# A change to a kernel

A Trainium2 kernel in Tile. Each change is traced through the code before it is run; then its result is given, and at the end why.

## The inputs

From the reference program:

~~~python
D_MODEL = 1024
BATCH = 1
SEQ = 1024
DEPTH = 1
DEC_BATCH = 8
DEC_SEQ = 4
PAST_LEN = 2048
PAGE_SIZE = 128
N_HEADS = 8
HEAD_DIM = 64
N_KV = 2
HPG = N_HEADS // N_KV
CMP_STRIDE = 16
CMP_LEN = 2 * CMP_STRIDE
SLC_BLOCK = 64
SLC_TOPK = 16
WINDOW = 512
Q_BLOCK = 128
SSM_WIDTH = D_MODEL // 2
SSM_GROUP = 16
N_SSM_GROUPS = SSM_WIDTH // SSM_GROUP
SSM_STATE = 64
N_MEM = 256
MEM_HEADS = 4
MEM_HEAD_DIM = 128
MEM_WIDTH = MEM_HEADS * MEM_HEAD_DIM
D_FF = 4 * D_MODEL
NSA_WIDTH = N_HEADS * HEAD_DIM
KV_WIDTH = N_KV * HEAD_DIM
MIX_WIDTH = NSA_WIDTH + SSM_WIDTH + MEM_WIDTH
OFF_KV = NSA_WIDTH
OFF_GN = OFF_KV + 6 * KV_WIDTH
OFF_U = OFF_GN + 3 * N_HEADS
OFF_MQ = OFF_U + SSM_WIDTH
OFF_GB = OFF_MQ + MEM_WIDTH
IN_WIDTH = OFF_GB + MIX_WIDTH
EPS = 1e-6
NEG_INF = -1e30
FORCED_SCORE = 1e9
kernel_name = 'hybrid_nsa_s5_memory_decode_step'
~~~

The reference program's inputs, by name, type and shape:

~~~text
x_prompt: float32 [1, 1024, 1024]
x_sample: float32 [8, 4, 1024]
cache_cmp_kv: float32 [1, 160, 128, 2, 2, 64]
cache_slc_kv: float32 [1, 160, 128, 2, 2, 64]
cache_win_kv: float32 [1, 8, 512, 2, 2, 64]
state_ssm_re: float32 [1, 8, 32, 64]
state_ssm_im: float32 [1, 8, 32, 64]
cache_mem_kv: float32 [1, 8, 256, 2, 4, 128]
page_table: int32 [8, 16]
mem_prompt: float32 [1, 256, 1024]
norm1_g: float32 [1, 1024]
w_in: float32 [1, 1024, 3864]
cmp_pe: float32 [1, 2, 32, 64]
cmp_w1: float32 [1, 2, 32, 64, 64]
cmp_w2: float32 [1, 2, 64, 64]
ssm_a_re: float32 [1, 32, 64]
ssm_a_im: float32 [1, 32, 64]
ssm_log_dt: float32 [1, 32]
ssm_b_re: float32 [1, 32, 64, 16]
ssm_b_im: float32 [1, 32, 64, 16]
ssm_c_re: float32 [1, 32, 16, 64]
ssm_c_im: float32 [1, 32, 16, 64]
ssm_d: float32 [1, 32, 16]
w_glu: float32 [1, 512, 512]
b_glu: float32 [1, 512]
mem_norm_g: float32 [1, 1024]
w_mem_kv: float32 [1, 1024, 1024]
w_o: float32 [1, 1536, 1024]
norm2_g: float32 [1, 1024]
w_ff1: float32 [1, 1024, 4096]
w_ff2: float32 [1, 4096, 1024]
final_norm_g: float32 [1024]
~~~

## The kernel

This version passes the check below. Parts that the changes do not touch are left out, as marked.

~~~python
import math
from contextlib import ExitStack
import numpy as np
import concourse.bass as bass
import concourse.tile as tile
from concourse import mybir
F32 = mybir.dt.float32
R32 = mybir.dt.float32r
BF16 = mybir.dt.bfloat16
I32 = mybir.dt.int32
U32 = mybir.dt.uint32
AF = mybir.ActivationFunctionType
ALU = mybir.AluOpType
AX = mybir.AxisListType
PSUM = bass.MemoryType.PSUM
DRAM = bass.MemoryType.DRAM
D = 1024
NP = 1024
NS = 32
NT = NP + NS
KT = D // 128
# ... lines 22 to 24 left out
def consts():
# ... lines 26 to 41 left out
    augq = np.zeros((64, 1032))
# ... lines 43 to 56 left out
    kn = 2048 + np.arange(4)[None, :]
    kc = 16 * np.arange(128)[None, :] + 31
    bias = lambda kk, bad: np.where(bad, NEG, sl * (kk - tp))
    c["sbias"] = np.concatenate([bias(key, False), bias(kn, kn > tp), bias(kn, kn > tp), bias(kw, kw < tp - 512),
                                 bias(kc, kc > tp)], axis=1)
    tri = (np.arange(30)[None, :] < np.arange(30)[:, None]).astype(np.float32).reshape(1, 900)
    same = (r[:, None] // 4 == r[None, :] // 4)
    m16 = np.where((r % 32) < 16, (r % 32) // 4, -1)
    c["srow"] = np.concatenate([same, hd[:, None] == np.arange(8), g_r[:, None] == np.arange(2),
                                m16[:, None] == np.arange(4), (r % 8)[:, None], np.tile(tri, (128, 1))], axis=1)
    tok = np.arange(32)
    et = np.zeros((32, 2, 128))
    for q in range(2):
        et[:, q] = (tok[:, None] // 4 == (r // 32 + 4 * q)[None, :]) & (tok[:, None] % 4 == t_r[None, :])
    c["etok"] = et.reshape(32, 256)
# ... lines 72 to 82 stand in the diff
            nc.scalar.activation(hi, src, AF.Copy)
        elif e_hi == "dve":
            nc.vector.tensor_copy(hi, src)
        else:
            nc.gpsimd.tensor_copy(hi, src)
        eng = nc.gpsimd if e_lo == "pool" else nc.vector
        eng.tensor_tensor(lo, src, hi.bitcast(F32), op=ALU.subtract)
    def mm3(self, ps, ahi, alo, bhi, blo, start, stop):
        mm = self.nc.tensor.matmul
        mm(ps, ahi, bhi, start=start, stop=False)
        mm(ps, ahi, blo, start=False, stop=False)
# ... lines 94 to 100 stand in the diff
        self.s_gn = dt("s_gn", [NT, 24])
# ... lines 102 to 116 stand in the diff
        self.in_proj()
        if self.stop == "in":
            return
# ... lines 120 to 122 left out
        self.upool.close()
        self.nsa_prompt()
        self.sample()
        self.ckpool.close()
# ... lines 127 to 129 left out
    def norm(self, t, ss, rstd, tmp, junk, r):
        nc = self.nc
        nc.scalar.activation(junk, t, AF.Square, accum_out=ss)
        nc.vector.tensor_scalar(ss, ss, 1.0 / D, EPS, op0=ALU.mult, op1=ALU.add)
        nc.scalar.activation(rstd, ss, AF.Sqrt)
        nc.vector.reciprocal(rstd, rstd)
        nc.vector.scalar_tensor_tensor(tmp, rstd, rstd, ss, op0=ALU.mult, op1=ALU.mult)
        nc.vector.tensor_scalar(tmp, tmp, -0.5, 1.5, op0=ALU.mult, op1=ALU.add)
        nc.vector.tensor_tensor(rstd, rstd, tmp, op=ALU.mult)
        nc.vector.tensor_scalar(t, t, rstd, None, op0=ALU.mult)
    def rows(self, name, dtype=F32):
# ... lines 141 to 148 stand in the diff
            hlo = pool.tile([128, KT, NT], R32, name="hlo")
            xs = A["x_sample"].rearrange("b t d -> (b t) d")
            ss = pool.tile([128, 9], F32, name="ss")
            rstd = pool.tile([128, 9], F32, name="rstd")
            tmp = pool.tile([128, 9], F32, name="tmp")
            for grp in ([0, 1, 2, 3], [4, 5, 6, 7, 8]):
                xt = {}
                for i in grp:
                    r = 128 if i < 8 else NS
                    t = self.rows(f"x{i}")
                    nc.sync.dma_start(t[:r, :D], A["x_prompt"][0, i * 128:(i + 1) * 128] if i < 8 else xs)
                    xt[i] = t
                    sq = self.rows(f"sq{i}")
                    self.norm(t[:r, :D], ss[:r, i:i + 1], rstd[:r, i:i + 1], tmp[:r, i:i + 1], sq[:r, :D], r)
# ... lines 163 to 176 left out
            def wload(c0, n):
                raw = pool.tile([128, KT, 280], F32, name="wraw", tag="wraw", bufs=2)
                hi = pool.tile([128, KT, 280], R32, name="whi", tag="whi", bufs=2)
# ... lines 180 to 186 left out
            for ci in range(5):
# ... lines 188 to 190 left out
                for i in range(9):
                    r = 128 if i < 8 else NS
                    tk = slice(i * 128, i * 128 + r)
# ... lines 194 to 196 left out
                    st = pool.tile([128, 280], F32, name="st", tag="st", bufs=4)
# ... lines 198 to 217 left out
            for ci in range(2):
                c0 = 1304 + ci * 256
                whi, wlo = wload(c0, 256)
                for j in range(9):
                    ps = psp.tile([128, 512], F32, name="pso", tag="pso", bufs=6)
                    if j < 8:
                        tk = slice(j, NP, 8)
                        r = 128
                    else:
                        tk = slice(NP, NT)
# ... lines 228 to 232 left out
                    else:
                        st = pool.tile([128, 280], F32, name="st", tag="st", bufs=4)
# ... lines 235 to 237 left out
            for ci in range(8):
                c0 = 1816 + ci * 256
                whi, wlo = wload(c0, 256)
                for m in range(2):
                    f = ci * 2 + m
                    if f >= 4:
                        row = self.rows(f"gb{f - 4}")
                        self.gb.append(row)
                    for o, n in CHUNKS:
# ... lines 247 to 250 left out
                        if f < 4:
                            st = pool.tile([128, 352], F32, name="st2", tag="st2", bufs=3)
                            nc.vector.tensor_copy(st, ps[:, :n])
                            nc.sync.dma_start(self.s_mq[f][:, o:o + n], st)
                        else:
# ... lines 256 to 263 stand in the diff
            mlo = pool.tile([128, KT, 256], R32, name="mlo")
            st3 = pool.tile([128, 3, 2], F32, name="st3")
            mt = []
            for i in range(2):
                t = pool.tile([128, D], F32, name="memx", tag="memx", bufs=2)
                nc.sync.dma_start(t, A["mem_prompt"][0, i * 128:(i + 1) * 128])
                j = pool.tile([128, D], F32, name="memj", tag="memj", bufs=1)
                self.norm(t, st3[:, 0, i:i + 1], st3[:, 1, i:i + 1], st3[:, 2, i:i + 1], j, 128)
                mt.append(t)
            for k in range(KT):
                ps = psp.tile([128, 512], F32, name="mpt", tag="mpt", bufs=2)
                for i in range(2):
                    nc.tensor.transpose(ps[:, i * 128:(i + 1) * 128], mt[i][:, k * 128:(k + 1) * 128], self.ident)
                nc.scalar.activation(mhi[:, k], ps[:, :256], AF.Copy, scale=gm[:, k:k + 1])
# ... lines 278 to 280 left out
            for ci in range(4):
                raw = pool.tile([128, KT, 256], F32, name="mraw", tag="mraw", bufs=2)
                hi = pool.tile([128, KT, 256], R32, name="mwhi", tag="mwhi", bufs=2)
# ... lines 284 to 289 left out
                for i in range(2):
                    ps = psp.tile([128, 512], F32, name="mpt", tag="mpt", bufs=2)
                    for k in range(KT):
                        tk = slice(i * 128, i * 128 + 128)
# ... lines 294 to 306 left out
            for jg in range(2):
                for h in range(4):
# ... lines 309 to 315 left out
                    S = psp.tile([128, 4, 256], F32, name="mS", tag="mS", bufs=2)
                    for j in range(4):
                        tk = slice(j * 128, j * 128 + 128)
# ... lines 319 to 321 left out
                    P = pool.tile([128, 4, 256], F32, name="mP", tag="mP", bufs=2)
# ... lines 323 to 327 left out
                    O = psp.tile([128, 512], F32, name="mO", tag="mO", bufs=2)
                    for i in range(2):
                        T = psp.tile([128, 512], F32, name="mpt", tag="mpt", bufs=2)
                        for j in range(4):
                            nc.tensor.transpose(T[:, j * 128:(j + 1) * 128], P[:, j, i * 128:(i + 1) * 128], self.ident)
                        PT = pool.tile([128, 512], F32, name="mPT", tag="mPT", bufs=2)
# ... lines 334 to 341 left out
        nc, A = self.nc, self.A
# ... lines 343 to 372 left out
    def compress(self, pool, psp, W, xc, nch, emit):
# ... lines 374 to 377 left out
        for kv in range(2):
            for g in range(2):
# ... lines 380 to 386 left out
                for l4 in range(8 * n // 512 if n >= 64 else 1):
                    per = 512 // n
                    T = psp.tile([128, 512], F32, name="cps", tag="cps", bufs=4)
# ... lines 390 to 403 left out
                nc.scalar.activation(his[:, :n], ps[64:128, :n], AF.Copy)
# ... lines 405 to 410 left out
    def compress_all(self):
        nc, tc, A = self.nc, self.tc, self.A
        ts = nc.vector.tensor_scalar
        self.CK = self.ckp_.tile([128, 8, 128], F32, name="CK")
        self.CV = self.ckp_.tile([128, 8, 128], F32, name="CV")
        self.ckp = self.ckp_.tile([128, 2, 64], F32, name="ckp")
        self.cvp = self.ckp_.tile([64, 128], F32, name="cvp")
# ... lines 418 to 424 stand in the diff
            nc.sync.dma_start(e16, A["c_e16"])
            pm = pool.tile([128, 1], F32, name="pm")
# ... lines 427 to 434 left out
            W = self.cmp_weights(pool, psp)
            ccmp = A["cache_cmp_kv"].rearrange("a (c l) f -> (a c) (l f)", l=16)
            for pr in range(4):
# ... lines 438 to 444 left out
                def emit(kv, g, G, pr=pr):
# ... lines 446 to 450 left out
                    else:
                        ps = pst()
                        for i in range(2):
                            nc.tensor.matmul(ps[:127, i * 64:(i + 1) * 64], G[:, i], W[2][:, 1, 0], start=True, stop=True)
                        nc.scalar.activation(self.CV[:127, pr * 2:pr * 2 + 2, g * 64:(g + 1) * 64],
                                             ps[:127, :128].rearrange("p (b d) -> p b d", b=2), AF.Copy)
                self.compress(pool, psp, W, xc, 128, emit)
            xc = pool.tile([128, 16, 2, 2, 64], F32, name="xc", tag="xc", bufs=2)
            nc.sync.dma_start(xc[:64].rearrange("n l k g d -> n (l k g d)"), self.s_kv[0][0:NP].rearrange("(n l) f -> n (l f)", l=16))
            def emit(kv, g, G):
                ps = pst()
                if kv == 0:
                    nc.tensor.matmul(ps[:, :63], W[2][:, 0].rearrange("e a d -> e (a d)"), G[:, 0], start=True, stop=True)
                    nc.vector.tensor_copy(self.ckp[:, g, 0:63], ps[:, :63])
                else:
                    nc.tensor.matmul(ps[:63, :64], G[:, 0], W[2][:, 1, 0], start=True, stop=True)
                    nc.vector.tensor_copy(self.cvp[:63, g * 64:(g + 1) * 64], ps[:63, :64])
# ... lines 468 to 474 stand in the diff
            nc.vector.tensor_copy(mkb, mk[:, :376])
            idb = pool.tile([128, 128], BF16, name="idb")
            nc.vector.tensor_copy(idb, self.ident)
            augq = pool.tile([128, 1032], F32, name="augq")
            nc.sync.dma_start(augq[64:128], A["c_augq"])
            KA = [[pool.tile([128, 1088], R32, name=f"KA{b}{g}") for g in range(2)] for b in range(2)]
            KB = [[pool.tile([128, 1088], R32, name=f"KB{b}{g}") for g in range(2)] for b in range(2)]
            V = [pool.tile([128, 8, 128], F32, name=f"V{b}") for b in range(2)]
# ... lines 483 to 489 stand in the diff
                    nc.gpsimd.tensor_copy(KB[0][g][64:128], augk[64:128])
                    nc.gpsimd.tensor_copy(KB[1][g][64:128, 0:1024], augk[64:128, 64:1088])
                    nc.gpsimd.tensor_copy(KB[1][g][64:128, 1024:1088], augk[64:128, 0:64])
                def stack(ps, n, dsts):
                    hi = kp.tile([128, 512], R32, name="khi", tag="khi", bufs=2)
                    nc.scalar.activation(hi[:, :n], ps[:, :n], AF.Copy)
                    for ka, kb in dsts:
                        nc.vector.tensor_tensor(ka[64:128], ps[64:128, :n], hi[64:128, :n].bitcast(F32), op=ALU.subtract)
                        nc.gpsimd.tensor_copy(ka[0:64], hi[0:64, :n].bitcast(F32))
                        nc.gpsimd.tensor_copy(kb[0:64], hi[0:64, :n].bitcast(F32))
                for b in range(2):
                    kd = kp.tile([128, 8, 2, 2, 64], F32, name="kd", tag="kd", bufs=1)
                    src = self.s_kv[1 + b][0:NP, 0:128].rearrange("(j p) (g d) -> p j g d", p=128, g=2)
                    for dd in range(2):
                        for g in range(2):
                            nc.sync.dma_start(kd[:, :, g, dd], src[:, :, g])
                    for g in range(2):
                        for hf in range(2):
                            ps = psp.tile([128, 512], F32, name="kps", tag="kps", bufs=2)
                            for a in range(4):
                                nc.tensor.transpose(ps[:, a * 128:(a + 1) * 128], kd[:, hf * 4 + a, g].rearrange("p a d -> p (a d)"), self.ident)
                            o = (64 if b == 0 else 0) + hf * 512
# ... lines 512 to 589 stand in the diff
                if br == 0 and j == 0:
# ... lines 591 to 615 stand in the diff
        tt(t1, ar, br, op=ALU.mult)
        tt(t2, ai, bi, op=ALU.mult)
        tt(orr, t1, t2, op=ALU.subtract)
        tt(t1, ar, bi, op=ALU.mult)
        tt(t2, ai, br, op=ALU.mult)
        tt(oi, t1, t2, op=ALU.add)
# ... lines 622 to 632 stand in the diff
                    self.split(yhi[:, k], ylo[:, k], yT[:, k], e_lo="dve")
                raw = sp.tile([128, 4, 512], F32, name="graw")
                whi = sp.tile([128, 4, 512], R32, name="gwhi")
                wlo = sp.tile([128, 4, 512], R32, name="gwlo")
# ... lines 637 to 641 left out
                for m in range(4):
                    ms = slice(m * 128, m * 128 + 128)
                    for o, n in CHUNKS:
                        ps = psp.tile([128, 512], F32, name="gps", tag="gps", bufs=6)
                        for k in range(4):
                            self.mm3(ps[:, :n], whi[:, k, ms], wlo[:, k, ms], yhi[:, k, o:o + n], ylo[:, k, o:o + n], k == 0, k == 3)
                        sg = sp.tile([128, 352], F32, name="sg", tag="sg", bufs=3)
                        nc.scalar.activation(sg, ps[:, :n], AF.Sigmoid, bias=bg[:, m:m + 1])
                        gr = self.gb[4 + m][:, o:o + n]
                        nc.gpsimd.tensor_tensor(sg, sg, yT[:, m, o:o + n], op=ALU.mult)
                        tt(gr, sg, gr, op=ALU.mult)
    def ssm_core(self, sp, psp, yT):
        nc, A = self.nc, self.A
        tt, ts, stt = nc.vector.tensor_tensor, nc.vector.tensor_scalar, nc.vector.scalar_tensor_tensor
        ident = self.ident
# ... lines 657 to 723 left out
        t1, t2 = t16("t1"), t16("t2")
# ... lines 725 to 735 left out
        tt(t1, ar, ar, op=ALU.mult)
        tt(t2, ai, ai, op=ALU.mult)
        tt(den, t1, t2, op=ALU.add)
        nc.vector.reciprocal(den, den)
        ts(am1, abr, -1.0, None, op0=ALU.add)
        tt(t1, am1, ar, op=ALU.mult)
        tt(t2, abi, ai, op=ALU.mult)
        tt(fr, t1, t2, op=ALU.add)
        tt(fr, fr, den, op=ALU.mult)
        tt(t1, abi, ar, op=ALU.mult)
        tt(t2, am1, ai, op=ALU.mult)
        tt(fi, t1, t2, op=ALU.subtract)
# ... lines 748 to 773 left out
        for i, n in enumerate(("ssm_c_re", "ssm_c_im")):
# ... lines 775 to 780 left out
            pv = pt.rearrange("p (g r c) -> p g r c", r=2, c=16)
# ... lines 782 to 810 left out
        GPH = 8
        for hf in range(2):
# ... lines 813 to 860 left out
            T = sp.tile([128, 2 * GPH, 128], F32, name="Tt", tag="Tt")
# ... lines 862 to 880 left out
            GT = sp.tile([128, 2, GPH, 128], F32, name="GT", tag="BA")
# ... lines 882 to 899 left out
            W = GT
# ... lines 901 to 957 left out
        for i, n in enumerate(("re", "im")):
            pt = pst()
            nc.tensor.transpose(pt[:16, 0:128], HF[:, i], ident)
# ... lines 961 to 964 left out
            nc.tensor.transpose(pt[:, 0:128], HS[:, i].rearrange("p b g -> p (b g)"), ident)
# ... lines 966 to 968 left out
    def sample(self):
        nc, tc, A = self.nc, self.tc, self.A
# ... lines 971 to 977 stand in the diff
            nc.sync.dma_start(sb, A["c_sbias"])
            sr = pool.tile([128, 1043], F32, name="sr")
# ... lines 980 to 983 left out
            idx, CK, CV = self.idx, self.CK, self.CV
            qs = pool.tile([32, 512], F32, name="qs")
            nc.sync.dma_start(qs, self.s_q[NP:NT])
# ... lines 987 to 989 left out
            for i in range(4):
                nc.tensor.transpose(pt[:, i * 32:(i + 1) * 32], qs[:, i * 128:(i + 1) * 128], ident[:32, :32])
# ... lines 992 to 1016 left out
            for Q in range(2):
# ... lines 1018 to 1071 left out
                cm = pool.tile([128, 2, 30, 30], F32, name="cm", tag="cm", bufs=1)
# ... lines 1073 to 1086 left out
                O = psp.tile([128, 512], F32, name="O", tag="sO", bufs=1)
                units = [("s", lg) for lg in range(4)] + [("w", 0), ("c", 0)]
                first = True
                for kind, lg in units:
                    pt = pst()
                    PT = pool.tile([128, 512], F32, name="PTs", tag="PTs", bufs=2)
# ... lines 1093 to 1123 left out
                pv = pt[:64, 0:128].rearrange("p (b g t h) -> p b g t h", g=2, t=4, h=4)
                for hd in range(8):
                    g, h = hd // 4, hd % 4
                    gr = self.gb[hd // 2][(hd % 2) * 64:(hd % 2) * 64 + 64, c0:c0 + 16].rearrange("p (b t) -> p b t", t=4)
# ... lines 1128 to 1155 left out
                PT = pool.tile([128, 512], F32, name="PTs", tag="PTs", bufs=2)
                nc.vector.tensor_copy(PT[:, :256], pt[:, :256])
                O = psp.tile([128, 512], F32, name="O", tag="sO", bufs=1)
# ... lines 1159 to 1163 left out
                ts(os_, O[:, 0:128], mm_[:, 0:1], None, op0=ALU.mult)
                for h in range(1, 4):
                    stt(os_, O[:, h * 128:(h + 1) * 128], mm_[:, h:h + 1], os_, op0=ALU.mult, op1=ALU.add)
                pt = pst()
                nc.tensor.transpose(pt[:, 0:128], os_, ident)
                pv = pt[:, 0:128].rearrange("p (b x) -> p b x", b=4)
                for h in range(4):
                    gr = self.gb[8 + h][:, c0:c0 + 16].rearrange("p (b t) -> p b t", t=4)
                    tt(gr, pv[:, :, h * 4:h * 4 + 4], gr, op=ALU.mult)
    def tail(self):
        nc, tc, A = self.nc, self.tc, self.A
        tt, ts, stt = nc.vector.tensor_tensor, nc.vector.tensor_scalar, nc.vector.scalar_tensor_tensor
        ident = self.ident
        xsv = A["x_sample"].rearrange("b t d -> (b t) d")
# ... lines 1178 to 1184 stand in the diff
                    l = pool.tile([128, NT], R32, name=f"mxl{k}")
                    self.split(h, l, self.gb[k], e_lo="dve")
# ... lines 1187 to 1193 stand in the diff
                nc.sync.dma_start(gg[:, :KT], A["norm2_g"][0].rearrange("(k p) -> p k", p=128), allow_slow_non_contiguous=True)
                gf = rp.tile([128, D], F32, name="gf")
                nc.sync.dma_start(gf, A["final_norm_g"].rearrange("(o d) -> o d", o=1).to_broadcast([128, D]))
                for m in range(KT):
                    mc = slice(m * 128, m * 128 + 128)
                    raw = pool.tile([128, 12, 128], F32, name="oraw", tag="oraw", bufs=2)
                    hi = pool.tile([128, 12, 128], R32, name="ohi", tag="ohi", bufs=2)
                    lo = pool.tile([128, 12, 128], R32, name="olo", tag="olo", bufs=2)
                    nc.sync.dma_start(raw, A["w_o"][0][:, mc].rearrange("(k p) c -> p k c", p=128))
                    self.split(hi, lo, raw)
# ... lines 1204 to 1206 left out
                    for i0 in (0, 4, 8):
                        pt = psp.tile([128, 512], F32, name="xps", tag="xps", bufs=2)
                        for i in range(i0, min(i0 + 4, 9)):
                            nc.tensor.transpose(pt[:, (i - i0) * 128:(i - i0) * 128 + rows(i)], xr[:rows(i), i], ident[:rows(i), :rows(i)])
                        n = 512 if i0 < 8 else NS
                        nc.scalar.activation(acc[:, m, i0 * 128:i0 * 128 + n], pt[:, :n], AF.Copy)
                    for o, n in CHUNKS:
                        ps = psp.tile([128, 512], F32, name="ops", tag="ops", bufs=6)
# ... lines 1215 to 1221 stand in the diff
                nc.vector.memset(ones, 1.0)
                for o, n in CHUNKS:
                    cs = slice(o, o + n)
                    ps = psp.tile([128, 512], F32, name="fps", tag="fps", bufs=8)
                    for k in range(KT):
                        nc.scalar.activation(hhi[:, k, cs], acc[:, k, cs], AF.Copy, scale=gg[:, k:k + 1])
                        stt(hlo[:, k, cs], acc[:, k, cs], gg[:, k:k + 1], hhi[:, k, cs].bitcast(F32), op0=ALU.mult, op1=ALU.subtract)
                        sq = pool.tile([128, 352], F32, name="sq", tag="sq", bufs=2)
                        nc.scalar.activation(sq[:, :n], acc[:, k, cs], AF.Square)
                        nc.tensor.matmul(ps[:, :n], ones, sq[:, :n], start=k == 0, stop=k == KT - 1)
                    ts(ms[:, cs], ps[:, :n], 1.0 / D, EPS, op0=ALU.mult, op1=ALU.add)
                for k in range(KT):
                    nc.gpsimd.tensor_tensor(acc[:, k], acc[:, k], ms, op=ALU.mult)
                NG = 2
                for gi in range(32 // NG):
                    hid = []
                    for m in range(gi * NG, gi * NG + NG):
                        mc = slice(m * 128, m * 128 + 128)
                        raw = pool.tile([128, KT, 128], F32, name="fraw", tag="fraw", bufs=3)
                        hi = pool.tile([128, KT, 128], R32, name="f1hi", tag="f1hi", bufs=2)
# ... lines 1242 to 1246 left out
                        for o, n in CHUNKS:
                            ps = psp.tile([128, 512], F32, name="fps", tag="fps", bufs=8)
                            for k in range(KT):
                                self.mm3(ps[:, :n], hi[:, k], lo[:, k], hhi[:, k, o:o + n], hlo[:, k, o:o + n], k == 0, k == KT - 1)
# ... lines 1251 to 1253 left out
                            nc.scalar.activation(yh[:, o:o + n], r, AF.Copy)
                            tt(yl[:, o:o + n], r, yh[:, o:o + n].bitcast(F32), op=ALU.subtract)
                        raw2 = pool.tile([128, KT, 128], F32, name="fraw", tag="fraw", bufs=3)
                        hi2 = pool.tile([128, KT, 128], R32, name="f2hi", tag="f2hi", bufs=4)
                        lo2 = pool.tile([128, KT, 128], R32, name="f2lo", tag="f2lo", bufs=4)
                        nc.sync.dma_start(raw2.rearrange("p k c -> p (k c)"), A["w_ff2"][0][mc])
                        self.split(hi2, lo2, raw2)
                        hid.append((yh, yl, hi2, lo2))
                    for m in range(KT):
                        for o, n in CHUNKS:
                            ps = psp.tile([128, 512], F32, name="fps", tag="fps", bufs=8)
# ... lines 1265 to 1271 stand in the diff
                    ps = psp.tile([128, 1024], F32, name="yps", tag="yps", bufs=3)
                    for k in range(KT):
                        nc.tensor.transpose(ps[:r, k * 128:(k + 1) * 128], acc[:, k, tk], ident)
                    pm = psp.tile([128, 512], F32, name="pms", tag="pms", bufs=2)
                    nc.tensor.transpose(pm[:r, 0:32], ms[0:32, tk], ident[:32, :32])
                    sc = pool.tile([128, 6], F32, name="sc", tag="sc", bufs=3)
                    j = pool.tile([128, D], F32, name="fj", tag="fj", bufs=2)
# ... lines 1279 to 1281 left out
                    stt(sc[:r, 0:1], sc[:r, 0:1], 1.0 / D, sc[:r, 2:3], op0=ALU.mult, op1=ALU.mult)
# ... lines 1283 to 1313 left out
def kernel(**inputs):
# ... lines 1315 to 1318 left out
    for name, a in inputs.items():
        a = np.ascontiguousarray(a)
        arrays[name] = a.reshape(_VIEWS.get(name, a.shape))
    for name, a in consts().items():
        arrays["c_" + name] = a
# ... lines 1324 to 1330 stand in the diff
    return tuple(r.results[0][name].reshape(full) for name, _, full in _OUTS)
~~~

## The check

Each version is built for the chip and then run in the instruction-level simulator with its race detector on. The run must end, and the outputs must be finite and agree with the reference within bounds. A version can fail by a data race, a semaphore race, a deadlock, NaN or inf, wrong values, a read of memory that it has not written, or a refusal by the build. The simulator fills memory that was never written with NaN and refuses most reads of bytes that still belong to an earlier tile. Tile gives a tile its slot at its first write; tiles of one tag take their slots in the order in which the code first writes them, while other ready work may be reordered; a deadlock over slots is found when the kernel is built.

## Change 1, to the kernel above

~~~diff
--- before.py
+++ after.py
@@ -72,11 +72,23 @@
     c["e16"] = np.arange(16)[:, None] == (r // 8)[None, :]
     c["eye16"] = np.tile(np.eye(16), (8, 1))
     return {k: np.ascontiguousarray(v, dtype=np.float32) for k, v in c.items()}
+def merge(a, b):
+    i = j = 0
+    while i < len(a) or j < len(b):
+        if j >= len(b) or (i < len(a) and i * len(b) <= j * len(a)):
+            a[i]()
+            i += 1
+        else:
+            b[j]()
+            j += 1
 class Build:
     def __init__(self, ctx, tc, A, stop=None):
         self.ctx, self.tc, self.nc, self.A = ctx, tc, tc.nc, A
         self.stop = stop
         self.xb = 1
+        self.backlog = 10
+        ET = mybir.EngineType
+        self.man = {ET.PE, ET.DVE, ET.Activation}
     def split(self, hi, lo, src, e_hi="act", e_lo="pool", scale=None):
         nc = self.nc
         if e_hi == "act":
@@ -94,7 +106,7 @@
         mm(ps, alo, bhi, start=False, stop=stop)
     def run(self):
         nc, tc, A, ctx = self.nc, self.tc, self.A, self.ctx
-        self.dram = ctx.enter_context(tc.tile_pool(name="dram", bufs=1, space=DRAM))
+        self.dram = ctx.enter_context(tc.tile_pool(name="dram", bufs=1, space=DRAM, reuse_waits="tile"))
         dt = lambda n, s: self.dram.tile(s, F32, name=n)
         self.s_q = dt("s_q", [NT, 512])
         self.s_kv = [dt(f"s_kv{i}", [NT, 256]) for i in range(3)]
@@ -102,15 +114,15 @@
         self.s_us = dt("s_us", [NS, 512])
         self.s_K = dt("s_K", [32, 16, 128])
         self.s_mq = dt("s_mq", [4, 128, NT])
-        self.cst = ctx.enter_context(tc.tile_pool(name="cst", bufs=1))
+        self.cst = ctx.enter_context(tc.tile_pool(name="cst", bufs=1, reuse_waits="tile"))
         self.pstack = ExitStack()
-        self.per = self.pstack.enter_context(tc.tile_pool(name="per", bufs=1, side="right"))
+        self.per = self.pstack.enter_context(tc.tile_pool(name="per", bufs=1, side="right", reuse_waits="tile"))
         self.ident = self.cst.tile([128, 128], F32, name="ident")
         nc.sync.dma_start(self.ident, A["c_ident"])
         self.ckpool = ExitStack()
-        self.ckp_ = self.ckpool.enter_context(tc.tile_pool(name="ck", bufs=1))
+        self.ckp_ = self.ckpool.enter_context(tc.tile_pool(name="ck", bufs=1, reuse_waits="tile"))
         self.upool = ExitStack()
-        up = self.upool.enter_context(tc.tile_pool(name="up", bufs=1))
+        up = self.upool.enter_context(tc.tile_pool(name="up", bufs=1, reuse_waits="tile"))
         self.U = up.tile([128, 32, 8, 16], F32, name="U")
         self.epst = self.cst.tile([128, 1], F32, name="epst")
         nc.vector.memset(self.epst, EPS)
@@ -141,8 +153,8 @@
         return self.per.tile([128, NT], dtype, name=name, tag="row", bufs=12)
     def in_proj(self):
         nc, tc, A = self.nc, self.tc, self.A
-        with tc.tile_pool(name="inp", bufs=1) as pool, \
-             tc.tile_pool(name="inps", bufs=1, space=PSUM) as psp:
+        with tc.tile_pool(name="inp", bufs=1, reuse_waits="tile") as pool, \
+             tc.tile_pool(name="inps", bufs=1, space=PSUM, reuse_waits="tile") as psp:
             g1 = self.cst.tile([128, KT], F32, name="g1")
             nc.sync.dma_start(g1, A["norm1_g"][0].rearrange("(k p) -> p k", p=128), allow_slow_non_contiguous=True)
             hhi = pool.tile([128, KT, NT], R32, name="hhi")
@@ -256,8 +268,8 @@
                             nc.scalar.activation(row[:, o:o + n], ps[:, :n], AF.Sigmoid)
     def mem_prompt(self):
         nc, tc, A = self.nc, self.tc, self.A
-        with tc.tile_pool(name="mp", bufs=1) as pool, \
-             tc.tile_pool(name="mps", bufs=1, space=PSUM) as psp:
+        with tc.tile_pool(name="mp", bufs=1, reuse_waits="tile") as pool, \
+             tc.tile_pool(name="mps", bufs=1, space=PSUM, reuse_waits="tile") as psp:
             gm = pool.tile([128, KT], F32, name="gm")
             nc.sync.dma_start(gm, A["mem_norm_g"][0].rearrange("(k p) -> p k", p=128), allow_slow_non_contiguous=True)
             mhi = pool.tile([128, KT, 256], R32, name="mhi")
@@ -418,7 +430,7 @@
         self.idx = idx = self.ckp_.tile([128, 8], U32, name="idx")
         nc.vector.memset(self.CK, 0.0)
         nc.vector.memset(self.ckp, 0.0)
-        with tc.tile_pool(name="cm", bufs=1) as pool, tc.tile_pool(name="cmp", bufs=1, space=PSUM) as psp:
+        with tc.tile_pool(name="cm", bufs=1, reuse_waits="tile") as pool, tc.tile_pool(name="cmp", bufs=1, space=PSUM, reuse_waits="tile") as psp:
             def pst():
                 return psp.tile([128, 512], F32, name="aps", tag="cps", bufs=4)
             e16 = pool.tile([16, 128], F32, name="e16s")
@@ -468,7 +480,7 @@
             self.compress(pool, psp, W, [xc], 64, emit)
     def nsa_prompt(self):
         nc, tc, A = self.nc, self.tc, self.A
-        with tc.tile_pool(name="np", bufs=1) as pool:
+        with tc.tile_pool(name="np", bufs=1, reuse_waits="tile") as pool:
             mk = pool.tile([128, 377], F32, name="mk")
             nc.sync.dma_start(mk, A["c_mask"])
             mkb = pool.tile([128, 376], BF16, name="mkb")
@@ -483,7 +495,7 @@
             CV = self.cvp
             for b in range(2):
                 nc.sync.dma_start(V[b], self.s_kv[1 + b][0:NP, 128:256].rearrange("(j p) c -> p j c", p=128))
-            with tc.tile_pool(name="npk", bufs=1) as kp, tc.tile_pool(name="npkp", bufs=1, space=PSUM) as psp:
+            with tc.tile_pool(name="npk", bufs=1, reuse_waits="tile") as kp, tc.tile_pool(name="npkp", bufs=1, space=PSUM, reuse_waits="tile") as psp:
                 augk = kp.tile([128, 1088], F32, name="augk")
                 nc.sync.dma_start(augk[64:128], A["c_augk"])
                 for g in range(2):
@@ -512,78 +524,101 @@
                             stack(ps, 512, [(KA[b][g][:, o:o + 512], KB[b][g][:, o:o + 512])])
                 for g in range(2):
                     stack(self.ckp[:, g], 64, [(KA[0][g][:, 0:64], KB[0][g][:, 0:64]), (KA[1][g][:, 1024:1088], KB[1][g][:, 1024:1088])])
-            with tc.tile_pool(name="npp", bufs=1, space=PSUM) as psp, tc.tile_pool(name="npw", bufs=1) as pool:
+            with tc.tile_pool(name="npp", bufs=1, space=PSUM, reuse_waits="tile") as psp, tc.tile_pool(name="npw", bufs=1, reuse_waits="tile") as pool:
+                units = []
                 for j in range(8):
-                    tk = slice(j * 128, j * 128 + 128)
-                    qd = pool.tile([128, 8, 2, 64], F32, name="qd", tag="qd", bufs=2)
-                    for dd in range(2):
-                        nc.sync.dma_start(qd[:, :, dd], self.s_q[tk].rearrange("p (h d) -> p h d", d=64))
-                    gn = pool.tile([128, 3, 8], F32, name="gn", tag="gn", bufs=2)
-                    nc.sync.dma_start(gn.rearrange("p b h -> p (b h)"), self.s_gn[tk])
                     for g in range(2):
-                        self.nsa_tile(pool, psp, j, g, qd, gn, KA, KB, V, CV, mk, mkb, idb, augq)
-    def nsa_tile(self, pool, psp, j, g, qd, gn, KA, KB, V, CV, mk, mkb, idb, augq):
+                        units += self.nsa_units(pool, psp, j, g, KA, KB, V, CV, mk, mkb, idb, augq)
+                units[0]["prep"]()
+                with tc.manual_schedule(engines=self.man):
+                    queue = []
+                    for ui, u in enumerate(units):
+                        Bs = u["B"]()
+                        if ui + 1 < len(units) and units[ui + 1]["prep"]:
+                            Bs.insert(2, units[ui + 1]["prep"])
+                        room = max(0, len(queue) - self.backlog)
+                        for bi, f in enumerate(Bs):
+                            f()
+                            for _ in range(room * (bi + 1) // len(Bs) - room * bi // len(Bs)):
+                                queue.pop(0)()
+                        u["fin"]()
+                        queue += u["D"]()
+                    for f in queue:
+                        f()
+    def nsa_units(self, pool, psp, j, g, KA, KB, V, CV, mk, mkb, idb, augq):
         nc = self.nc
-        T = psp.tile([128, 512], F32, name="T", tag="T", bufs=2)
-        for i in range(4):
-            nc.tensor.transpose(T[:, i * 128:(i + 1) * 128], qd[:, g * 4 + i].rearrange("p a d -> p (a d)"), self.ident)
-        QA = pool.tile([128, 512], R32, name="QA", tag="QA", bufs=2)
-        QB = pool.tile([128, 512], R32, name="QB", tag="QB", bufs=2)
-        nc.scalar.activation(QA, T, AF.Copy)
-        nc.vector.tensor_tensor(QB[0:64], T[0:64], QA[0:64].bitcast(F32), op=ALU.subtract)
-        nc.gpsimd.tensor_scalar(QB[64:128], augq[64:128, g * 512:(g + 1) * 512], augq[64:128, 1024 + j:1025 + j], None, op0=ALU.mult)
-        st = pool.tile([128, 3, 3, 4], F32, name="nst", tag="nst", bufs=3)
-        O = psp.tile([128, 512], F32, name="O", tag="O", bufs=2)
-        ntile = j + 1
-        wtile = min(j + 1, 5)
+        ctx = {}
+        def prep():
+            tk = slice(j * 128, j * 128 + 128)
+            if g == 0:
+                qd = pool.tile([128, 8, 2, 64], F32, name="qd", tag="qd", bufs=2)
+                for dd in range(2):
+                    nc.sync.dma_start(qd[:, :, dd], self.s_q[tk].rearrange("p (h d) -> p h d", d=64))
+                gn = pool.tile([128, 3, 8], F32, name="gn", tag="gn", bufs=2)
+                nc.sync.dma_start(gn.rearrange("p b h -> p (b h)"), self.s_gn[tk])
+                self._qd = qd, gn
+            qd, ctx["gn"] = self._qd
+            T = psp.tile([128, 512], F32, name="T", tag="T", bufs=2)
+            for i in range(4):
+                nc.tensor.transpose(T[:, i * 128:(i + 1) * 128], qd[:, g * 4 + i].rearrange("p a d -> p (a d)"), self.ident)
+            QA = pool.tile([128, 512], R32, name="QA", tag="QA", bufs=2)
+            QB = pool.tile([128, 512], R32, name="QB", tag="QB", bufs=2)
+            nc.gpsimd.tensor_scalar(QB[64:128], augq[64:128, g * 512:(g + 1) * 512], augq[64:128, 1024 + j:1025 + j], None, op0=ALU.mult)
+            nc.scalar.activation(QA, T, AF.Copy)
+            nc.vector.tensor_tensor(QB[0:64], T[0:64], QA[0:64].bitcast(F32), op=ALU.subtract)
+            ctx["QA"], ctx["QB"] = QA, QB
+            ctx["st"] = pool.tile([128, 3, 3, 4], F32, name="nst", tag="nst", bufs=3)
+            ctx["n"] = 0
+        total = (j + 1) + min(j + 1, 5) + 1
         cmp_in = 0 if j < 7 else 1
-        n_mm = [0]
-        total = ntile + wtile + 1
+        units = []
         for b in range(2):
-            nk = ntile if b == 0 else wtile
-            kt0 = 0 if b == 0 else j + 1 - nk
-            has_c = cmp_in == b
-            W = nk * 128 + (64 if has_c else 0)
-            kc0 = (64 - (64 if has_c else 0)) if b == 0 else kt0 * 128
-            slc_off = 64 if (b == 0 and has_c) else 0
-            c_off = 0 if b == 0 else nk * 128
-            if W <= 512:
-                w0 = W
-                base = 0
-            else:
-                t1 = (nk + 1) // 2 if b == 0 else 2
-                w1 = t1 * 128 if b == 0 else t1 * 128 + (64 if has_c else 0)
-                w0 = W - w1
-                base = 512 - w0
-            segs = [(0, w0)] + ([(w0, W - w0)] if W > w0 else [])
-            Ps = []
-            for i in range(4):
+            units.append(self.nsa_unit(pool, psp, j, g, b, ctx, prep if b == 0 else None, total, cmp_in == b,
+                                       KA, KB, V, CV, mk, mkb, idb))
+        return units
+    def nsa_unit(self, pool, psp, j, g, b, ctx, prep, total, has_c, KA, KB, V, CV, mk, mkb, idb):
+        nc = self.nc
+        nk = j + 1 if b == 0 else min(j + 1, 5)
+        kt0 = 0 if b == 0 else j + 1 - nk
+        W = nk * 128 + (64 if has_c else 0)
+        kc0 = (64 - (64 if has_c else 0)) if b == 0 else kt0 * 128
+        slc_off = 64 if (b == 0 and has_c) else 0
+        c_off = 0 if b == 0 else nk * 128
+        w0, base = W, 0
+        if W > 512:
+            w1 = (nk + 1) // 2 * 128 if b == 0 else 256 + (64 if has_c else 0)
+            w0 = W - w1
+            base = 512 - w0
+        segs = [(0, w0)] + ([(w0, W - w0)] if W > w0 else [])
+        masks = [(slc_off + (nk - 1) * 128, 128, mkb[:, 0:128])]
+        if b == 1 and j >= 4:
+            masks.append((0, 128, mkb[:, 128:256]))
+        if has_c:
+            masks.append((c_off, 64, mkb[:, 312 - 8 * j:376 - 8 * j]))
+        parts = [(1 + b, slc_off, nk * 128)] + ([(0, c_off, 64)] if has_c else [])
+        Ps = [None] * 4
+        def head(i):
+            def f():
+                QA, QB, st = ctx["QA"], ctx["QB"], ctx["st"]
                 S = psp.tile([128, 1024], F32, name="S", tag="S", bufs=2)
                 qs = slice(i * 128, i * 128 + 128)
-                masks = []
-                dg = slc_off + (nk - 1) * 128
-                masks.append((dg, 128, mkb[:, 0:128]))
-                if b == 1 and j >= 4:
-                    masks.append((0, 128, mkb[:, 128:256]))
-                if has_c:
-                    masks.append((c_off, 64, mkb[:, 256 + 56 - 8 * j:256 + 56 - 8 * j + 64]))
                 for so, sw in segs:
-                    ms = [m for m in masks if so <= m[0] < so + sw]
                     o = S[:, base + so:base + so + sw]
                     ks = slice(kc0 + so, kc0 + so + sw)
                     nc.tensor.matmul(o, QA[:, qs], KA[b][g][:, ks], start=True, stop=False)
-                    for mo, mw, mt in ms:
-                        nc.tensor.matmul(S[:, base + mo:base + mo + mw], idb, mt, start=False, stop=False, skip_group_check=True)
+                    for mo, mw, mt in masks:
+                        if so <= mo < so + sw:
+                            nc.tensor.matmul(S[:, base + mo:base + mo + mw], idb, mt, start=False, stop=False, skip_group_check=True)
                     nc.tensor.matmul(o, QB[:, qs], KB[b][g][:, ks], start=False, stop=True)
-                P = pool.tile([128, 1088], F32, name="P", tag="P", bufs=8)
-                parts = [(1 + b, slc_off, nk * 128)]
-                if has_c:
-                    parts.append((0, c_off, 64))
+                P = pool.tile([128, 1088], F32, name="P", tag="P", bufs=12)
                 for br, o, w in parts:
                     sl = slice(base + o, base + o + w)
                     nc.vector.tensor_reduce(st[:, 0, br, i:i + 1], S[:, sl], axis=AX.X, op=ALU.max, negate=True)
                     nc.scalar.activation(P[:, o:o + w], S[:, sl], AF.Exp, bias=st[:, 0, br, i:i + 1], accum_out=st[:, 1, br, i:i + 1])
-                Ps.append(P)
+                Ps[i] = P
+            return f
+        def fin():
+            st, gn = ctx["st"], ctx["gn"]
             for br, o, w in parts:
                 nc.vector.reciprocal(st[:, 2, br], st[:, 1, br])
                 nc.vector.tensor_tensor(st[:, 2, br], st[:, 2, br], gn[:, br, g * 4:(g + 1) * 4], op=ALU.mult)
@@ -591,25 +626,45 @@
                     nc.vector.tensor_scalar(st[:, 2, br], st[:, 2, br], mk[:, 376:377], None, op0=ALU.mult)
                 for i in range(4):
                     nc.vector.tensor_scalar(Ps[i][:, o:o + w], Ps[i][:, o:o + w], st[:, 2, br, i:i + 1], None, op0=ALU.mult)
-            items = [(slc_off + a * 128, 128, V[b][:, kt0 + a, g * 64:(g + 1) * 64]) for a in range(nk)]
-            if has_c:
-                items.append((c_off, 63, CV[:63, g * 64:(g + 1) * 64]))
-            for o, w, v in items:
+        items = [(slc_off + a * 128, 128, V[b][:, kt0 + a, g * 64:(g + 1) * 64]) for a in range(nk)]
+        if has_c:
+            items.append((c_off, 63, CV[:63, g * 64:(g + 1) * 64]))
+        PTs = {}
+        def tstep(t):
+            def f():
+                o, w, v = items[t]
                 T = psp.tile([128, 512], F32, name="T", tag="T", bufs=2)
                 for i in range(4):
                     nc.tensor.transpose(T[:w, i * 128:(i + 1) * 128], Ps[i][:, o:o + w], self.ident)
                 PT = pool.tile([128, 512], F32, name="PT", tag="PT", bufs=4)
-                if n_mm[0] % 2 == 0:
+                self._ev = (getattr(self, "_ev", 0) + 1) % 5
+                if self._ev in (0, 1, 2, 3, 4):
                     nc.scalar.activation(PT[:w], T[:w], AF.Copy)
                 else:
                     nc.vector.tensor_copy(PT[:w], T[:w])
-                pv = PT.rearrange("k (a c q) -> k c a q", a=2, c=2)
+                PTs[t] = PT
+            return f
+        def pvstep(t):
+            def f():
+                o, w, v = items[t]
+                if ctx["n"] == 0:
+                    ctx["O"] = psp.tile([128, 512], F32, name="O", tag="O", bufs=2)
+                O, n = ctx["O"], ctx["n"]
+                pv = PTs[t].rearrange("k (a c q) -> k c a q", a=2, c=2)
                 for c in range(2):
-                    nc.tensor.matmul(O[c * 64:(c + 1) * 64, :256], v, pv[:w, c], start=n_mm[0] == 0, stop=n_mm[0] == total - 1)
-                n_mm[0] += 1
-        for a in range(2):
-            gr = self.gb[2 * g + a][:, j * 128:(j + 1) * 128]
-            nc.vector.tensor_tensor(gr, O[:, a * 128:(a + 1) * 128], gr, op=ALU.mult)
+                    nc.tensor.matmul(O[c * 64:(c + 1) * 64, :256], v, pv[:w, c], start=n == 0, stop=n == total - 1)
+                ctx["n"] += 1
+                if ctx["n"] == total:
+                    for a in range(2):
+                        gr = self.gb[2 * g + a][:, j * 128:(j + 1) * 128]
+                        nc.vector.tensor_tensor(gr, O[:, a * 128:(a + 1) * 128], gr, op=ALU.mult)
+            return f
+        def D():
+            seq = [tstep(0)]
+            for t in range(1, len(items)):
+                seq += [tstep(t), pvstep(t - 1)]
+            return seq + [pvstep(len(items) - 1)]
+        return {"prep": prep, "B": lambda: [head(i) for i in range(4)], "fin": fin, "D": D}
     def cmul(self, orr, oi, ar, ai, br, bi, t1, t2, eng=None):
         eng = eng or self.nc.vector
         tt = eng.tensor_tensor
@@ -622,11 +677,11 @@
     def ssm(self):
         nc, tc, A = self.nc, self.tc, self.A
         tt, ts, stt = nc.vector.tensor_tensor, nc.vector.tensor_scalar, nc.vector.scalar_tensor_tensor
-        with tc.tile_pool(name="ss", bufs=1) as pool:
+        with tc.tile_pool(name="ss", bufs=1, reuse_waits="tile") as pool:
             yT = pool.tile([128, 4, NT], F32, name="yT")
-            with tc.tile_pool(name="ss1", bufs=1) as sp, tc.tile_pool(name="ss1p", bufs=1, space=PSUM) as psp:
+            with tc.tile_pool(name="ss1", bufs=1, reuse_waits="tile") as sp, tc.tile_pool(name="ss1p", bufs=1, space=PSUM, reuse_waits="tile") as psp:
                 self.ssm_core(sp, psp, yT)
-            with tc.tile_pool(name="ss2", bufs=1) as sp, tc.tile_pool(name="ss2p", bufs=1, space=PSUM) as psp:
+            with tc.tile_pool(name="ss2", bufs=1, reuse_waits="tile") as sp, tc.tile_pool(name="ss2p", bufs=1, space=PSUM, reuse_waits="tile") as psp:
                 yhi = sp.tile([128, 4, NT], R32, name="yhi")
                 ylo = sp.tile([128, 4, NT], R32, name="ylo")
                 for k in range(4):
@@ -971,7 +1026,7 @@
         tt, ts, stt = nc.vector.tensor_tensor, nc.vector.tensor_scalar, nc.vector.scalar_tensor_tensor
         ident = self.ident
         nc.scalar.dma_start(A["new_win_s"][:, 0:508, :], A["cache_win_kv"][:, 4:512, :])
-        with tc.tile_pool(name="sa", bufs=1) as pool, tc.tile_pool(name="sap", bufs=1, space=PSUM) as psp:
+        with tc.tile_pool(name="sa", bufs=1, reuse_waits="tile") as pool, tc.tile_pool(name="sap", bufs=1, space=PSUM, reuse_waits="tile") as psp:
             def pst():
                 return psp.tile([128, 512], F32, name="aps", tag="cps", bufs=4)
             sb = pool.tile([128, 2696], F32, name="sb")
@@ -1178,7 +1233,7 @@
         rows = lambda i: 128 if i < 8 else NS
         with ExitStack() as st:
             acc = None
-            with tc.tile_pool(name="wo", bufs=1) as pool, tc.tile_pool(name="wop", bufs=1, space=PSUM) as psp:
+            with tc.tile_pool(name="wo", bufs=1, reuse_waits="tile") as pool, tc.tile_pool(name="wop", bufs=1, space=PSUM, reuse_waits="tile") as psp:
                 mhi, mlo = [], []
                 for k in range(12):
                     h = pool.tile([128, NT], R32, name=f"mxh{k}")
@@ -1187,7 +1242,7 @@
                     mhi.append(h)
                     mlo.append(l)
                 self.pstack.close()
-                rp = st.enter_context(tc.tile_pool(name="acc", bufs=1, side="right"))
+                rp = st.enter_context(tc.tile_pool(name="acc", bufs=1, side="right", reuse_waits="tile"))
                 acc = rp.tile([128, KT, NT], F32, name="acc")
                 ms = rp.tile([128, NT], F32, name="msb")
                 gg = rp.tile([128, 2 * KT], F32, name="gg")
@@ -1215,7 +1270,7 @@
                         for k in range(12):
                             self.mm3(ps[:, :n], hi[:, k], lo[:, k], mhi[k][:, o:o + n], mlo[k][:, o:o + n], k == 0, k == 11)
                         tt(acc[:, m, o:o + n], ps[:, :n], acc[:, m, o:o + n], op=ALU.add)
-            with tc.tile_pool(name="ff", bufs=1) as pool, tc.tile_pool(name="ffp", bufs=1, space=PSUM) as psp:
+            with tc.tile_pool(name="ff", bufs=1, reuse_waits="tile") as pool, tc.tile_pool(name="ffp", bufs=1, space=PSUM, reuse_waits="tile") as psp:
                 hhi = pool.tile([128, KT, NT], R32, name="h2hi")
                 hlo = pool.tile([128, KT, NT], R32, name="h2lo")
                 ones = pool.tile([128, 128], F32, name="ones")
@@ -1265,7 +1320,7 @@
                             for a, (yh, yl, h2, l2) in enumerate(hid):
                                 self.mm3(ps[:, :n], h2[:, m], l2[:, m], yh[:, o:o + n], yl[:, o:o + n], a == 0, a == NG - 1)
                             tt(acc[:, m, o:o + n], ps[:, :n], acc[:, m, o:o + n], op=ALU.add)
-            with tc.tile_pool(name="fin", bufs=1) as pool, tc.tile_pool(name="finp", bufs=1, space=PSUM) as psp:
+            with tc.tile_pool(name="fin", bufs=1, reuse_waits="tile") as pool, tc.tile_pool(name="finp", bufs=1, space=PSUM, reuse_waits="tile") as psp:
                 for i in range(9):
                     r = rows(i)
                     tk = slice(i * 128, i * 128 + r)
@@ -1324,7 +1379,7 @@
     A = {name: nc.dram_tensor(name, a.shape, mybir.dt.from_np(a.dtype), kind="ExternalInput").ap() for name, a in arrays.items()}
     for name, shape, _ in _OUTS:
         A[name] = nc.dram_tensor(name, shape, F32, kind="ExternalOutput").ap()
-    with tile.TileContext(nc) as tc:
+    with tile.TileContext(nc, schedule_with_timeline_sim=True) as tc:
         with ExitStack() as ctx:
             Build(ctx, tc, A).run()
     r = run_bass_kernel_spmd(nc, [arrays], core_ids=[0])
~~~

### Trace

**1. The hunks in order.**
- `merge` is added and never called in the printed lines. `self.backlog = 10` and `self.man = {PE, DVE, Activation}` are added.
- Every `tile_pool` gains `reuse_waits="tile"`. Names, sides and spaces stay.
- `nsa_prompt` no longer calls `nsa_tile` sixteen times. It builds 32 units, runs `units[0]["prep"]()`, and then emits the rest inside `tc.manual_schedule(engines=self.man)`, with the transposes and PV matmuls held in a Python list `queue`.
- `nsa_tile` becomes `prep`, `head`, `fin`, `tstep` and `pvstep`. Tags touched: qd 2, gn 2, T 2, QA 2, QB 2, nst 3, S 2, P 8 -> 12, PT 4, O 2.
- The evacuation choice becomes `self._ev in (0, 1, 2, 3, 4)`, which is always ScalarE.
- `TileContext` gets `schedule_with_timeline_sim=True`.

**2. Space.** PSUM: S is `[128, 1024]` F32, two banks, times 2 = 4. T takes 2 and O takes 2, so the total is 8 banks, the whole of PSUM. The key pool's `kp`/`npkp` scope is closed before this one opens. SBUF: P grows by 4 x 4352 = 17,408 bytes. The printed neighbours are:
- KA and KB, 8 x 4352
- V, 8192
- rows, 12 x 4224
- P, 52,224
- QA, QB and PT, 16 KiB
- qd, 8 KiB
- CK and CV, 8 KiB

These come to about 180 KiB with the small tiles, against about 208 KiB usable. The SBUF tiles of `cst` may include unseen ones, but nothing printed suggests trouble.

**3. Arithmetic of the split units.** For j=7, b=0: nk=8, W=1024, w1=4*128=512, w0=512, base=0. For j=7, b=1: nk=5, has_c true, W=704, w1=256+64=320, w0=384, base=128. The old code gave the same (t1=2, 256+64). The mask slice `312 - 8*j : 376 - 8*j` equals the old `256+56-8j`. `masks` is filtered per segment as before. Shapes and indices agree.

**4. Does the accumulation in O stay right when deferred?** `total` is nk0+nk1+1. For j=0 it is 3: unit b=0 has items nk=1 plus the compressed one = 2, and unit b=1 has 1. `ctx["n"]` runs 0, 1, 2, with start at 0 and stop at 2. The two halves c=0,1 write partitions 0-63 and 64-127, different quadrants, so the Trainium skill's PSUM page lets both use a first-matmul flag in one bank. The queue is FIFO, so the b=0 steps precede those of b=1. This closes.

**5. Are the ctx names set before use?** `prep` of unit ui+1 is inserted at `Bs.insert(2, ...)`, and so runs during unit ui. `self._qd` is set at g=0 and read at g=1, two units later, before the next j overwrites it: the prep for (j+1, g0) comes during (j, g1, b1). `ctx["gn"]` captures the tile. `PTs[t]` is set by `tstep(t)`, which precedes `pvstep(t)` in `D()`. `Ps` is filled by the heads before `fin`. All closed.

**6. The nst, QA and QB slots.** After `prep`, QA is read only by the heads of its two units. The next group's QA is written during the b=1 unit, and 2 slots suffice because the group before last has finished its heads. nst has 3 slots, and its last readers are in `fin`, emitted before any later head. Closed.

**7. The P slots.** Each head writes one new P through `nc.scalar.activation(P[:, o:o + w], ...)`, and there are 12 slots. The last readers of a P are the transposes in `tstep`, emitted only when the queue is popped. Is the queue popped early enough? The length of `D()` is 2*len(items).
- ui=0 (j0,g0,b0): queue 0, room 0, 4 P tiles (P0-P3). Items are 1+1=2, so 4 steps are pushed. Queue 4.
- ui=1 (j0,g0,b1): room max(0, 4-10)=0, P4-P7. 1 item, 2 steps. Queue 6.
- ui=2 (j0,g1,b0): room max(0, 6-10)=0, P8-P11. 2 items, 4 steps. Queue 10.
- ui=3 (j0,g1,b1): room max(0, 10-10)=0, P12-P15. Nothing is popped.

P12 therefore needs the slot of P0 while no `tstep` of unit 0 has been emitted.

**8. When is the first tstep emitted?** After ui=3 the queue is 12. At ui=4 the room is 2 and `len(Bs)` is 4, since unit 5 has prep None. The pops are 2*(bi+1)//4 - 2*bi//4: bi=0 gives 0, bi=1 gives 1, bi=2 gives 0, bi=3 gives 1. So `tstep(0)` of unit 0 is emitted after head(1) of unit 4. P0 also needs `tstep(1)`, the compressed columns, which is the second pop and comes after head(3) of unit 4. On the TensorE order it stands behind all four heads of unit 3 and all four of unit 4.

**9. Can TensorE reach that point?** S has 2 slots. In unit 3, head(0) and head(1) put scores in the two S slots. ScalarE reaches the Exp of head(0), which is the first write of P12, and waits for P0's slot. The Exp is a reader of head(0)'s S, so that S is not released. After the inserted prep's transposes, TensorE comes to head(2), whose matmul is the first write of a third S and waits for head(0)'s S. The cycle is:
- the Exp waits for the release of P0;
- P0's release waits for the transposes in `tstep(0)` and `tstep(1)` of unit 0;
- those stand behind head(2) of unit 3 on TensorE;
- head(2) waits for S;
- S waits for the Exp.

**10. Can the scheduler escape by pulling the transposes forward?** The old code let ready work move. Here the emission is inside `tc.manual_schedule(engines=self.man)`, whose set names PE, DVE and Activation, the engines of every member of the cycle. As the name and the explicit interleave of `queue.pop(0)()` show, those engines keep the written order. A larger S count would not help either: unit 4's heads precede the release, and they read the QA whose copy stands behind the waiting Exp on ScalarE. Only a builder that reorders despite the manual block would avoid it, and no printed line shows one.

**11. Could P0 be released earlier?** Its readers are `fin`'s in-place scaling and `nc.tensor.transpose(T[:w, ...], Ps[i][:, o:o + w], self.ident)` for both items. The release needs all accessors, so `fin` alone does not free the slot. `reuse_waits="tile"` may change how waits are attached, but it cannot let P12 overwrite bytes still to be transposed without corrupting them.

**12. Remaining places.** `gr` multiplications move to the last pvstep, still on VectorE, each on its own gb columns. The GpSimd write of `QB[64:128]` reads `augq` from SBUF and is legal. PT has 4 slots, and each `pvstep(t-1)` follows `tstep(t)`, so at most 2 are live. T has 2 slots, each read by its evacuation right after. These are fine.

**13. Weighing.** The one fault is the P ring: 12 slots are exactly three units, while the first three j=0 units yield only 10 queued steps, equal to the backlog, so unit 3 asks for a thirteenth P before any reader of the first is issued. With fixed engine order this holds on every schedule. It should be met while the kernel is built, as a deadlock over slots, before any value is computed.

Verdict before the run: it deadlocks (chance of passing: 7 in 100).

### Result

The version deadlocked.

~~~text
DeadlockException: Deadlock detected!
Tile gn_7926 (needed by I-7927, InstDMACopy from kernel.py::558) is waiting for a slot of tag 'gn' (without tag= or offset=, a tile's tag is its name) of pool 'npw' (bufs=2); all of that tag's slots are held by gn_7470, gn_7653.
Tile qd_8239 (needed by I-8240, InstDMACopy from kernel.py::556) is waiting for a slot of tag 'qd' (without tag= or offset=, a tile's tag is its name) of pool 'npw' (bufs=2); all of that tag's slots are held by qd_7650, qd_7923.
Tile QB_7777 (needed by I-7778, InstTensorScalarPtr from kernel.py::566) is waiting for a slot of tag 'QB' (without tag= or offset=, a tile's tag is its name) of pool 'npw' (bufs=2); all of that tag's slots are held by QB_7558, QB_7661.
Tile S_7666 (needed by I-7667, InstMatmult from kernel.py::608) is waiting for a slot of tag 'S' (without tag= or offset=, a tile's tag is its name) of pool 'npp' (bufs=2); all of that tag's slots are held by S_7636, S_7643.
Tile P_7640 (needed by I-7642, InstActivation from kernel.py::617) is waiting for a slot of tag 'P' (without tag= or offset=, a tile's tag is its name) of pool 'npw' (bufs=12); all of that tag's slots are held by P_7490, P_7500, P_7510, P_7520, P_7542, P_7549, P_7567, P_7574, P_7588, P_7598, P_7608, P_7618.
If the tiles on a line above must be live at the same time, raise bufs= for their tag or give some of them another tag.
  line 1382, in kernel: with tile.TileContext(nc, schedule_with_timeline_sim=True) as tc:
~~~

## Trying a fix

Steps 7 to 9 hold: `P_7640` is the thirteenth P against bufs=12, and `S_7666` is unit 3's third score tile, with `S_7636` and `S_7643` held. Every transpose of unit ui-2 must be popped before unit ui+1. Sixteen P slots would still fail at backlog 10.

~~~diff
--- before.py
+++ after.py
@@ -532,10 +532,10 @@
                 units[0]["prep"]()
                 with tc.manual_schedule(engines=self.man):
-                    queue = []
+                    queue, held = [], 0
                     for ui, u in enumerate(units):
                         Bs = u["B"]()
                         if ui + 1 < len(units) and units[ui + 1]["prep"]:
                             Bs.insert(2, units[ui + 1]["prep"])
-                        room = max(0, len(queue) - self.backlog)
+                        room = max(0, len(queue) - min(self.backlog, held))
                         for bi, f in enumerate(Bs):
                             f()
@@ -543,5 +543,7 @@
                                 queue.pop(0)()
                         u["fin"]()
-                        queue += u["D"]()
+                        steps = u["D"]()
+                        held = len(steps)
+                        queue += steps
                     for f in queue:
                         f()
~~~

At unit ui the pops leave at most the steps of unit ui-1, so every reader of a P from unit ui-2 is emitted before unit ui+1 asks for its slot; three units times four heads fit 12 slots. Unit 2 pops 4 steps, unit 3 pops 2. The other rings release earlier in written order, and no space is added. What remains is a fault hidden behind the deadlock, perhaps in the changed `reuse_waits` or the later phases. Chance of passing: 83 in 100.

The patched version passed the check.

The run confirms that capping the backlog by `held` ends the deadlock; the patched version was not run on a chip. It cures the fault and keeps the deferred queue and the manual block. It gives up some lookahead: the limit falls below 10 wherever the unit before queued fewer steps, as in the first `j` tiles. There it also pops the trailing `pvstep`s, which hold no P. That sixteen slots would fail follows by count, if the named engines keep the written order; no run tried it. That the transposes "must be popped before unit ui+1" is sufficient but not always necessary: the two S slots let that unit's first two heads be issued while its first Exp waits.

## Why change 1 failed

The deciding rule is that a slot is freed only after all accessors of its tile, and that tiles of one tag are first written in code order. The second half is stated in the check; the first is how Tile releases a tile. The cycle also needs the named engines to keep the written order, so that the transposes cannot pass unit 3's third head. Before the change, `nsa_tile` emitted the transposes of one branch's four P tiles before the next branch's heads, and no manual block was there.

On a chip. The build stops while the instructions are being ordered, so no program exists and nothing reaches a chip.

The trace in hindsight. Steps 7 to 9 decided it; the message shows the waits on P and S, and the pop positions of step 8 follow by count. Step 13 is wrong to say "before any reader of the first is issued": the in-place scaling in `fin` reads P0 and is emitted in unit 0, and it is the transposes that are still missing. Step 10 rested on the name `manual_schedule`; the deadlock fits that reading, but neither run tests it alone, since the patched version keeps the block. Step 2 left the SBUF total open; the patched version adds no tile and was built, so the space sufficed. No second fault showed.

To carry over. When a change defers a tile's last readers into a backlog under a fixed engine order, count the tiles of the tag written before the last reader of the oldest one is emitted and compare that with `bufs`, starting with the smallest units, which queue the fewest steps. A count above `bufs` deadlocks where that reader stands behind work that waits, directly or through another ring, for the new tile.
